# A change to a kernel

A Trainium2 kernel in raw Bass. Each change is traced through the code before it is run; then its result is given, and at the end why.

## The inputs

From the reference program:

~~~python
D_MODEL = 1024
BATCH = 1
SEQ = 256
DEPTH = 2
DEC_BATCH = 8
DEC_SEQ = 4
PAST_LEN = 2048
PAGE_SIZE = 128
POOL_WINDOWS = (2, 4, 8, 16)
N_POOL_GROUPS = len(POOL_WINDOWS)
POOL_GROUP = D_MODEL // 8
POOL_W = N_POOL_GROUPS * POOL_GROUP
POOL_STATE = max(POOL_WINDOWS) - 1
ATT_GROUPS = ((128, 1), (512, 4), (2048, 16))
N_ATT_GROUPS = len(ATT_GROUPS)
HEAD_DIM = 64
HEADS_PER_GROUP = D_MODEL // 128
N_ATT_HEADS = N_ATT_GROUPS * HEADS_PER_GROUP
GROUP_W = HEADS_PER_GROUP * HEAD_DIM
QKV_W = N_ATT_GROUPS * GROUP_W
ATT_OUT_W = GROUP_W
N_BRANCH = 2
IN_COLS = POOL_W + 3 * QKV_W + N_BRANCH * D_MODEL
Q_BLOCK = 128
ALIBI_MAX = 8.0
D_FF = ((8 * D_MODEL // 3 + 255) // 256) * 256
N_EXPERTS = 8
TOP_K = 2
D_FF_EXPERT = 7 * D_MODEL // 2
MOE_BLOCK_ROWS = 512
N_DENSE = (DEPTH + 1) // 2
N_MOE = DEPTH // 2
RMS_EPS = 1e-6
NEG_INF = -1e30
kernel_name = 'hybrid_pool_dilated_attn_decoder_step'
~~~

## The kernel

This version passes the check below. Parts that the changes do not touch are left out, as marked.

~~~python
import numpy as np
from contextlib import ExitStack
import concourse.bass as bass
from concourse import mybir
from concourse.alu_op_type import AluOpType as ALU
F32 = mybir.dt.float32
I32 = mybir.dt.int32
U32 = mybir.dt.uint32
F32R = mybir.dt.float32r
ACT = mybir.ActivationFunctionType
AX = mybir.AxisListType
PART = 128
D = 1024
KT = D // PART
SEQ, DB, DS = 256, 8, 4
NS = DB * DS
T = SEQ + NS
LAYERS = 2
H, HD, G = 8, 64, 3
GW = H * HD
J = GW // PART
QKV = G * GW
HEADS = G * H
QUAD = 32
POOL_W = 512
PG = POOL_W // PART
# ... lines 27 to 34 left out
NE, FE = 8, 3584
ET = FE // PART
# ... lines 37 to 39 left out
CH = 2048
# ... lines 41 to 43 left out
HB = 2
BH = DB // HB
ROWS = BH * DS * H
TT = ((0, 128), (128, 128), (256, 32))
SLOTS = 96
SB = SLOTS // QUAD
BLOCKS = 3
EW = (384, 512)
EA = (0, EW[0])
EXTRA = NE * (BLOCKS - 1)
ITEMS = NE + EXTRA
LOW, HIGH = 41216, 11984
SLOPES = np.exp2(-8.0 * np.arange(1, G * H + 1) / (G * H)).astype(np.float32).reshape(G, H)
def shape_constants():
# ... lines 58 to 61 left out
    keys = np.arange(SEQ)[None, :]
    for at, g, d in ((0, 0, 2 * p - keys), (SEQ, 0, 2 * p + 1 - keys), (2 * SEQ, 1, 2 * (p - f)), (2 * SEQ + PART, 2, 2 * (p - f))):
# ... lines 64 to 78 left out
        for half in range(HB):
# ... lines 80 to 108 left out
V_LOADS = value_loads()
GATE_AHEAD = 16
def chunk_kinds():
    steps = ["W" if kind == "G" else "C" for kind, _ in V_LOADS]
    keys = ["C"] * (N_CACHE // 2)
    keys.insert(GATE_AHEAD, steps[0])
    return ["W"] * N_IN + keys + steps[1:] + ["W"] * (KT + N_DENSE)
class Tally:
    def __init__(self, sem, layer, before=0):
        self.sem, self.layer, self.before = sem, layer, before
    def at(self, L, n):
        return self.before + L * self.layer + n
class Banks:
    def __init__(self):
        self.where, self.uses, self.turn = {}, [0] * 8, {}
    def put(self, name, pool=tuple(range(8))):
        n = self.turn.get(pool, 0)
        self.turn[pool] = n + 1
# ... lines 127 to 129 left out
KPOOL, SS_BANKS, O_BANKS, UPOOL, UKPOOL = (0, 1, 2, 3), (5, 6), (7, 6), (0, 1, 2, 3, 4), ((6, 7), (7,))
def prompt_units():
    return [(j, qt) for j in range(J) for qt in range(2)]
UNITS = prompt_units()
NU = len(UNITS)
# ... lines 135 to 172 stand in the diff
for _i in range(3):
    AFTER[16 + 2 * _i] = [("bc", 4 * _i + _x) for _x in range(4)]
    AFTER.setdefault(KEY_FACTORS_AT[_i], []).extend([("bc", 12 + 4 * _i + _x) for _x in range(4)])
ROW_TILES = {31: [("kt", 0), ("vt", 0)], 32: [("vt", 1)], 34: [("kt", 1)], 35: [("kt", 2), ("vt", 2)]}
for _n, _kinds in ROW_TILES.items():
# ... lines 178 to 181 left out
def section_pre():
    js = [(("x", tt, 0), None) for tt in range(3)] + [(("gain", 0), None)]
    return js + [(("x", tt, 1), None) for tt in range(3)]
# ... lines 185 to 187 left out
    if i == 0:
        return [("pb", 0), ("pb", 1), ("ab", 0), ("ab", 1)]
    return [(name, 2 * i + x) for x in range(2) for name in ("pb", "ab")]
def key_jobs(at):
# ... lines 192 to 198 stand in the diff
def section_attention():
    js = [(("u", c), (4, 5, 6, 7)) for c in range(PG)]
    for n in range(36):
        if n == 2:
            js.append((("ssq", 0), (3,)))
        if n in (2, 14):
            js.append((("hs", n // 12), SUMS))
        js.append((column_job(n), SIX))
        js += [(job, SIX) for job in AFTER.get(n, [])]
        if n == SCORES_AT:
            js += [(("S", 0, he), SUMS) for he in range(2)]
    for v in range(NU + 1):
        if v + 1 < NU:
            js += [(("S", v + 1, he), UPOOL) for he in range(2)]
        js += key_jobs(2 * v)
        if v >= 1:
            js.append((("O", v - 1), UPOOL))
# ... lines 216 to 222 stand in the diff
            js.append(((f"g{gate % 2}", gate // 2 * 2 + x), SIX))
            if (gate, x) == (KT - 1, 1):
                js.append((("ex", 1), KPOOL))
        if gate == 0:
            js += [(("pt", 1), KPOOL), (("pn", 1), KPOOL)]
        elif gate == EX0_GATE:
            js.append((("ex", 0), KPOOL))
    for i in range(KT // 2):
        js += [(job, None) for job in branch_tiles(i)]
    js += [(("wo", c), (c,)) for c in range(KT)]
    return js
def section_dense():
    js = [(("ssq", 1), None)]
# ... lines 236 to 238 left out
def section_moe_prep():
    js = [(("rl", 0), (0,))] + [(("xt", tt, hf), (1, 2, 3, 4, 5, 7)) for hf in range(2) for tt in range(3)]
# ... lines 241 to 243 left out
GATE_BANKS, UP_BANKS, PAIR, FOUR, ALL = (0, 1, 2), (3, 4, 5), (6, 7), (6, 7, 4, 5), tuple(range(8))
# ... lines 245 to 250 left out
def section_moe_item(before, ahead, extra=False):
    js = [(("eg", 0, r), GATE_BANKS) for r in range(SB)]
# ... lines 253 to 261 left out
        b.turn, start = {}, list(b.uses)
# ... lines 263 to 269 left out
N_CACHE = 2 * HB * (1 + 2 * BH)
# ... lines 271 to 274 left out
N_LAYER = N_ATT + N_DENSE
N_EXPERT = 4 * KT + ET // 2
def expert_chunks():
    size = [4 * EW[c // (2 * KT)] if c < 4 * KT else CH for c in range(N_EXPERT)]
    at, out, held = 0, [], []
    for c in list(range(N_EXPERT)) * 2:
        n = size[c] // UNIT
        assert at + n <= UNITS_HELD
        last = max([i for i, (a, k) in enumerate(held) if a < at + n and at < a + k], default=None)
# ... lines 284 to 286 left out
        at = (at + n) % UNITS_HELD
    assert at == 0
    return out
E_CHUNKS = expert_chunks()
E_SEMS = N_EXPERT // 2
C_CACHE, C_MERGE, C_UP, C_DOWN = N_IN, N_IN + N_CACHE, N_ATT, N_ATT + N_UP
assert N_LAYER % RING == 0 and N_EXPERT % E_SEMS == 0
N_SMALL = 7
R_CHOSEN, R_GAP = 17, 18
RPAD = 32
U_STORES = 1 + DB
KINDS = chunk_kinds()
C_OF = [c for c, kind in enumerate(KINDS) if kind == "W"]
W_OF = {c: w for w, c in enumerate(C_OF)}
NW_LAYER, NW_ATT = len(C_OF), sum(kind == "W" for kind in KINDS[:N_ATT])
NW = NW_LAYER + NW_ATT
# ... lines 303 to 309 stand in the diff
    return sum(DMAS[c] for c in range(n) if c % RING == s)
def build(nc, io):
    plans = plan([("pre", section_pre()), ("att", section_attention()), ("dense", section_dense())])
    pre_uses = plans["pre"][2]
    layer_uses = [a + b for a, b in zip(plans["att"][2], plans["dense"][2])]
    moe_start = [p + l + a for p, l, a in zip(pre_uses, layer_uses, plans["att"][2])]
    mplans = plan([("prep", section_moe_prep() + section_four(0, UP_BANKS)), ("first", section_moe_item(False, True)),
                   ("steady", section_moe_item(True, True)), ("last", section_moe_item(True, False)),
                   ("extra", section_moe_gather() + section_moe_item(False, False, True))])
    ctx = ExitStack()
    with ctx:
        sem = lambda name: ctx.enter_context(nc.semaphore(name))
        low_part = ctx.enter_context(nc.sbuf_tensor("low_part", [PART, LOW], F32))
# ... lines 323 to 325 left out
        def take(n, at=None):
# ... lines 327 to 330 left out
        def view(at, *shape):
            n = int(np.prod(shape))
            assert at + n <= LOW or LOW <= at and at + n <= LOW + HIGH, (at, n)
            flat = low_part[:, at:at + n] if at < LOW else high_part[:, at - LOW:at - LOW + n]
            if len(shape) == 1:
                return flat
            names = "abcd"[:len(shape)]
            kw = {names[i]: shape[i] for i in range(1, len(shape))}
            return flat.rearrange(f"p ({' '.join(names)}) -> p {' '.join(names)}", **kw)
# ... lines 340 to 345 left out
        def strided(base, skip, *dims):
            return bass.AP(base.tensor, base.offset + skip, [list(base.ap[0])] + [list(d) for d in dims])
# ... lines 348 to 374 left out
        router = view(take(KT * RPAD), KT, RPAD)
        router_bias = view(take(NE), NE)
# ... lines 377 to 394 left out
        qT, kT = view(q_at, 12, T), view(k_at, 12, T)
# ... lines 396 to 412 left out
        q_one_at = strips_at + 12 * ROWS
# ... lines 414 to 422 left out
        cacheT = [[view(ws_at + 2 * CH * free_half[L] + GW * i, J, 128) for i in range(CACHE_SLOTS)] for L in range(LAYERS)]
        keysT = [[view(ws_at + 2 * CH * free_half[L] + CH * i, BH, 4, 4, QUAD) for i in range(2)] for L in range(LAYERS)]
# ... lines 425 to 489 left out
        def expert_chunk(c):
            at, n, _ = E_CHUNKS[c]
# ... lines 492 to 500 left out
        router_zeroed = sem("router_pad_zeroed")
        router_scaled = sem("router_gains_applied")
        rows_copied = sem("router_rows_copied")
# ... lines 504 to 510 stand in the diff
        ident_loaded = sem("identity_loaded")
        x_loaded = [sem(f"x_columns_loaded{hf}") for hf in range(2)]
        half_loaded = sem("half_chunk_loaded")
# ... lines 514 to 516 left out
        sq_sum = Tally(sem("squares_added"), 2 * (KT - 1))
        gate_scaled = Tally(sem("gate_scaled"), 2 * KT)
        gate_ready = Tally(sem("gate_ready"), 2 * KT)
        hs_biased = Tally(sem("head_sums_biased"), 2)
        head_root = Tally(sem("head_root_ready"), 2)
# ... lines 522 to 526 left out
        gain_ready = Tally(sem("gain_ready"), 2)
        sq_ready = Tally(sem("squares_ready"), 16)
        rstd_ready = Tally(sem("rstd_ready"), 2)
        xn_ready = Tally(sem("xn_ready"), KT)
        win_ready = Tally(sem("window_ready"), 1 + 2 + 3 + 4)
        mean_ready = Tally(sem("mean_ready"), 2 * PG)
        hsq_ready = Tally(sem("head_squares_ready"), 24)
        hrstd_ready = Tally(sem("head_rstd_ready"), 2)
# ... lines 535 to 541 stand in the diff
        mh_ready = Tally(sem("merged_high_ready"), KT)
        ml_ready = Tally(sem("merged_low_ready"), KT)
        hh_ready = sem("hidden_high_ready")
        silu_ready = sem("up_silu_ready")
# ... lines 546 to 549 left out
        router_loaded = sem("router_loaded")
        max_ready = Tally(sem("max_ready"), 16)
        exp_ready = Tally(sem("exp_ready"), 16)
        rden_ready = Tally(sem("rden_ready"), 16)
        p_ready = Tally(sem("probs_ready"), 16 - 2 * ACT_SCALED)
        p_first = Tally(sem("first_probs_ready"), 2 * ACT_SCALED)
        scored = Tally(sem("cache_chunk_scored"), (NQ - 1) * HB)
        s_max = Tally(sem("s_max_ready"), HB)
        s_exp = Tally(sem("s_exp_ready"), HB)
        s_rden = Tally(sem("s_rden_ready"), HB)
        s_p = Tally(sem("s_probs_ready"), HB)
        merged_ready = Tally(sem("merged_ready"), KT)
# ... lines 562 to 589 left out
            def wait_full(self, e, job):
                b, u = self.where[job]
                e.wait_ge(full[b], self.base(b) + u + 1)
# ... lines 593 to 621 left out
        def wait_cache_slot(e, L, S, m):
            q = m // BH - CACHE_SLOTS // BH
            if q >= 0:
                half, n = q // NQ, q % NQ
                if n == NQ - 1:
                    S.wait_full(e, ("ss", half))
                else:
                    e.wait_ge(scored.sem, scored.at(L, half * (NQ - 1) + n + 1))
        def through_items(e, item):
            for i in range(NE):
                item(i, i, "first" if i == 0 else "steady" if i < NE - 1 else "last")
        def through_extras(e, item, at_end=None):
            e.wait_ge(flags_ready, 1)
            items = e.value_load(flags_i[0:1, 2, EXTRA - 1:EXTRA], min_val=NE, max_val=ITEMS)
            with e.If(items > NE):
                with e.Fori(0, EXTRA) as x:
                    flag = e.value_load(flags_i[0:1, 0, bass.ds(x, 1)], min_val=0, max_val=1)
                    seq = e.value_load(flags_i[0:1, 1, bass.ds(x, 1)], min_val=NE, max_val=ITEMS - 1)
                    with e.If(flag > 0):
# ... lines 641 to 661 stand in the diff
        def _(e):
            e.dma_start(ident, io["const_a"][:, 0:PART]).then_inc(ident_loaded, 16)
            def columns(w, a):
                return w.rearrange("(k p) n -> p k n", p=PART)[:, :, a:a + 256]
            for hf in range(2):
                for tt, (a, n) in enumerate(TT):
                    src = io["x_prompt"][0, a:a + n, :] if tt < 2 else io["x_sample"].rearrange("b t d -> (b t) d")
                    half = slice(D // 2 * hf, D // 2 * (hf + 1))
                    e.dma_start(x_raw[0:n, tt, half], src[:, half]).then_inc(x_loaded[hf], 16)
                k = slice(KT // 2 * hf, KT // 2 * (hf + 1))
                e.dma_start(view(slot(0), KT, 256)[:, k], columns(io["w_in"][0], 0)[:, k])\
                    .then_inc(loaded[0] if hf else half_loaded, 16)
            def send(L, c, parts):
                assert len(parts) == DMAS[c]
                before = L * N_LAYER + c - RING
                if before >= 0:
                    L0, c0 = divmod(before, N_LAYER)
                    if KINDS[c0] == "W":
# ... lines 680 to 689 stand in the diff
                for c in range(N_IN):
                    if (L, c) == (0, 0):
                        continue
                    send(L, c, [(view(slot(c), KT, 256), columns(io["w_in"][L], 256 * c))])
                    if (L, c) == (0, RING - 1):
                        e.dma_start(view(const_at + PART, const_end - const_at - PART), io["const_a"][:, PART:])\
                            .then_inc(tables_loaded, 16)
# ... lines 697 to 706 stand in the diff
                        dst = view(slot(c), BH, 4, 128)
                        src = src.rearrange("(k s) b (i d) -> i s b k d", k=4, i=4)
                        send(L, c, [(dst[QUAD * i:QUAD * (i + 1)], src[i]) for i in range(4)])
                    else:
                        send(L, c, [(view(slot(c), BH, 512), src)])
                c = C_CACHE
                keys = [("K", q) for q in range(HB * NQ)]
                keys.insert(GATE_AHEAD, V_LOADS[0])
                for kind, n in keys + V_LOADS[1:]:
# ... lines 716 to 725 left out
                for i in range(KT // 2):
                    send(L, c, [(view(slot(c), KT, 256), columns(io["w_out"][L], 256 * i))])
                    c += 1
                assert c == N_ATT
            def send_dense():
                for i in range(FT // 2):
                    for b, name in enumerate(("w1_dense", "w3_dense")):
                        c = C_UP + 2 * i + b
                        send(0, c, [(view(slot(c), KT, 256), columns(io[name][0], 256 * i))])
                w2 = io["w2_dense"][0].rearrange("(f p) n -> p f n", p=PART)
# ... lines 736 to 741 stand in the diff
            e.dma_start(view(moe_const_at, 128 * (1 + SB) + 3 + SB), io["const_m"]).then_inc(moe_small, 16)
            e.wait_ge(lo_ready, NW)
            e.wait_ge(v_stored, LAYERS * 16 * len(K_STORES))
            e.wait_ge(u_stored, LAYERS * 16 * U_STORES)
# ... lines 746 to 748 left out
            def send_item(ex, seq):
                down = io["we_down"][0, ex].rearrange("(f p) n -> p f n", p=PART)
                for c in range(N_EXPERT):
# ... lines 752 to 755 left out
                    if c < 4 * KT:
                        g, b, k = c // (2 * KT), c // KT % 2, c % KT
                        dst, src = expert_chunk(c), io[("we_gate", "we_up")[b]][0, ex, 128 * k:128 * (k + 1), 4 * EA[g]:4 * EA[g] + n]
                    else:
                        i = c - 4 * KT
                        dst, src = expert_chunk(c).rearrange("p (f n) -> p f n", f=2), down[:, 2 * i:2 * i + 2, :]
                    e.dma_start(dst, src).then_inc(expert_loaded[c % E_SEMS], 16)
# ... lines 763 to 781 left out
        def _(e):
# ... lines 783 to 793 left out
            def turn(out, in_, inc=None):
# ... lines 795 to 836 left out
            def attention(L):
# ... lines 838 to 890 left out
                def scores(v):
                    j, qt = UNITS[v]
                    for he in range(2):
                        S.wait_free(e, ("S", v, he))
                    for g in range(G):
                        at, w = BLOCK_AT[g], BLOCK_W[g]
                        for he in range(2):
                            p = slice(64 * he, 64 * he + 64)
                            keys = kT[p, 4 * g + j, 0:SEQ]
                            mm(S.ps(("S", v, he))[:, at:at + w], tile_tokens(qT[p, 4 * g + j, 0:SEQ], qt),
                               tile_tokens(keys, qt) if g else keys, True, True,
                               full[S.bank(("S", v, he))] if g == G - 1 else None)
# ... lines 903 to 953 left out
                def values(v):
# ... lines 955 to 957 left out
                    for he in range(2):
                        S.wait_read(e, ("T", v, he))
# ... lines 960 to 971 left out
                def release(n):
                    if n == NT - 1 or TILES[n + 1][0] != TILES[n][0]:
                        done.append(raw_used)
                def turn_cache(half, n):
                    job = ("kT", half, n)
                    tile = cache_tile(0, half, n)
                    S.wait_free(e, job)
                    for j in range(J):
                        turn(S.ps(job)[:, 128 * j:128 * (j + 1)], tile[:, 128 * j:128 * (j + 1)],
                             full[S.bank(job)] if j == J - 1 else None)
                    release(n)
# ... lines 983 to 990 stand in the diff
                               q_all[:, 4 * g + j].rearrange("p b t h -> p (b t h)"), kT[:, 4 * g + j, SEQ:T],
                               g == 0 and j == 0, False, mixed=True)
# ... lines 993 to 1002 stand in the diff
                            _, _, g, b, t = TILES[n]
                            inc = None
                            if (j, b) == (J - 1, BH - 1):
# ... lines 1006 to 1012 stand in the diff
                    e.wait_ge(s_p.sem, s_p.at(L, half + 1))
                    for name, lo, n in (("pt", 0, 128), ("pn", 128, NS)):
                        job = (name, half)
                        S.wait_free(e, job)
                        for g in range(G):
                            turn(S.ps(job)[0:n, 128 * g:128 * (g + 1)], s_probs[half][:, g, lo:lo + n],
                                 full[S.bank(job)] if g == G - 1 else None)
                def key_steps_at(at):
                    for kind, half, n in KEY_STEPS[at]:
                        if kind == "turn":
                            turn_cache(half, n)
                            continue
# ... lines 1025 to 1031 stand in the diff
                        scores(v + 1)
                    key_steps_at(2 * v)
                    if v == 1:
                        S.wait_read(e, ("vt", 2, 2))
                    if v >= 1:
                        values(v - 1)
                    key_steps_at(2 * v + 1)
                    if v < NU:
                        turn_probs(v)
                key_steps_at(KEY_SLOTS)
# ... lines 1042 to 1048 left out
                def cache_values(v):
                    half = v // NQ
                    job = ("OS", half)
                    if v % NQ == 0:
                        S.wait_free(e, job)
                        S.wait_read(e, ("pt", half))
                        S.wait_read(e, ("pn", half))
                        for g in range(G):
                            mm(S.ps(job), sp_new[half][0:NS, g, :], v_tok[0:NS, 2, g, :], g == 0, False, mixed=True)
                    for n in range(v % NQ * BH, (v % NQ + 1) * BH):
                        _, _, g, b, t = TILES[n]
                        tile = cache_tile(1, half, n)
                        p = sp_all[half][:, b, :] if g == 0 else sp_one[half][:, g - 1, DS * b + t, :]
                        last = n == NT - 1
# ... lines 1063 to 1183 left out
            def item(i, seq, kind):
                I = item_sec(seq, kind)
                ahead = kind in ("first", "steady")
                rows = xe_all[:, 0 if kind == "extra" else i]
# ... lines 1188 to 1198 left out
                def combine(name, tt):
                    for x in range(4):
                        I.wait_free(e, (name, tt, x))
                    for a in range(2):
                        for r in range(SB):
                            for x in range(4):
                                p, job, last = slice(QUAD * x, QUAD * (x + 1)), (name, tt, x), (a, r) == (1, SB - 1)
# ... lines 1206 to 1219 left out
                def four_outputs(i):
# ... lines 1221 to 1223 left out
                    for f in (2 * i, 2 * i + 1):
                        for r in range(SB):
                            job, last = ("ed", r // 2), f == ET - 1 and r in (1, 2)
# ... lines 1227 to 1231 left out
                for k in range(KT):
# ... lines 1233 to 1236 left out
                    if kind == "steady" and i == 4:
                        item_sec(0, "first").wait_read(e, ("xa", 1, k))
# ... lines 1239 to 1275 left out
        def _(e):
            def copy(S, job, out, in_):
                S.wait_full(e, job)
                S.freed(e.activation(out, in_, ACT.Copy), job)
# ... lines 1280 to 1285 left out
            def raw_high(L, k):
                e.activation(xn_split[:, 0, k, :], xT[:, k, :], ACT.Copy, scale=gain[:, k:k + 1]).then_inc(xh_ready.sem, 1)
            def first_halves(h):
# ... lines 1289 to 1293 left out
                e.activation(w_split[0][:, 0, half], view(slot(0), CH)[:, half], ACT.Copy).then_inc(first_high if h == 0 else hi_ready, 1)
            def split_high(L, w):
                c, gw = C_OF[w], L * NW_LAYER + w
                wait_chunk(e, L, c)
                if gw >= SRING:
                    e.wait_ge(split_used, gw - SRING + 1)
                e.activation(w_split[gw % SRING][:, 0, :], view(slot(c), CH), ACT.Copy).then_inc(hi_ready, 1)
            at = 0
            for name in ("norm_attn", "norm_ffn", "pool_scale"):
                src = io[name].rearrange("l (k p) -> (l k) p", p=PART)
                e.dma_start(gain_raw[at:at + src.shape[0], :], src).then_inc(gains_loaded, 16)
                at += src.shape[0]
            for name in ("q_norm", "k_norm"):
# ... lines 1307 to 1315 stand in the diff
                a, n = TT[tt]
                job = ("x", tt, hf)
                copy(pre, job, xT[:, 4 * hf:4 * hf + 4, a:a + n], pre.ps(job).rearrange("p (k t) -> p k t", k=4)[:, :, 0:n])
            def attention(L):
# ... lines 1320 to 1347 left out
                def scale(u):
                    e.wait_ge(rden_ready.sem, rden_ready.at(L, u + 1))
                    e.activation(probs[u % 4], probs[u % 4], ACT.Copy, scale=stats[:, 32 + u:33 + u]).then_inc(p_first.sem, 1)
                for n in range(37):
# ... lines 1352 to 1368 left out
                    for job in AFTER.get(c, []):
                        if job[0] == "vt":
                            _, g, tt = job
                            count = TT[tt][1]
                            copy(S, job, v_tok[0:count, tt, g, :], S.ps(job)[0:count])
                def cache_copies(at):
                    for kind, half, n in KEY_STEPS[at]:
                        if kind == "turn":
                            m = half * NT + n
                            wait_cache_slot(e, L, S, m)
                            copy(S, ("kT", half, n), cacheT[L][m % CACHE_SLOTS],
                                 S.ps(("kT", half, n)).rearrange("p (j m) -> p j m", j=J))
                scale(0)
                scale(1)
                for v in range(NU + 1):
                    for he in range(2):
                        cache_copies(2 * v + he)
                        if v + 1 < NU:
                            soften(2 * (v + 1) + he)
                    if v < NU:
                        for he in range(2):
                            copy(S, ("T", v, he), probsT[he], S.ps(("T", v, he)))
# ... lines 1391 to 1405 stand in the diff
                    split_high(L, W_MERGE + n + 1)
                    for x in range(2):
                        job = (f"g{n % 2}", n // 2 * 2 + x)
# ... lines 1409 to 1411 left out
                        if (n, x) == (KT - 1, 1):
                            S.wait_read(e, ("ex", 1))
                            e.activation(branch_split[1][:, 0], attT, ACT.Copy).then_inc(bh_ready.sem, 1)
                    if n == 0:
                        place_probs(e, L, S, 1)
                    elif n == 2:
                        S.wait_read(e, ("yp", PG - 1))
                        e.activation(branch_split[0][:, 0], poolT, ACT.Copy).then_inc(bh_ready.sem, 1)
# ... lines 1420 to 1435 left out
            def merge_high(e, L, c):
                e.wait_ge(merged_ready.sem, merged_ready.at(L, c + 1))
                e.activation(merged_split[0][:, c, :], merged[:, c, :], ACT.Copy).then_inc(mh_ready.sem, 1)
# ... lines 1439 to 1443 left out
            def place_probs(e, L, S, half):
                job = ("pt", half)
                S.wait_full(e, job)
                e.wait_ge(zeroed.sem, zeroed.at(L, 4))
                ps = S.ps(job)
                e.activation(sp_all[half].rearrange("p b r -> p (b r)"), ps[:, 0:128], ACT.Copy)
                for g in (1, 2):
                    one = view(sp_at[half] + ROWS + 512 * (g - 1), 512)
# ... lines 1452 to 1454 left out
            def ffn():
# ... lines 1456 to 1458 left out
                def hidden_high(f):
                    S.wait_read(e, ("fb", f))
                    e.activation(hid_split[:, 0, f, :], hid[f % 4], ACT.Copy).then_inc(hh_ready, 1)
# ... lines 1462 to 1534 left out
        def _(e):
            def copy(S, job, out, in_):
                S.wait_full(e, job)
                S.freed(e.tensor_copy(out, in_), job)
            def split_low(L, w):
                c, gw = C_OF[w], L * NW_LAYER + w
                e.wait_ge(hi_ready, gw + 1)
                s = w_split[gw % SRING]
                e.tensor_tensor(s[:, 1, :], view(slot(c), CH), s[:, 0, :].bitcast(F32), ALU.subtract).then_inc(lo_ready, 1)
# ... lines 1544 to 1598 left out
            def attention(L):
# ... lines 1600 to 1615 left out
                def mean(g):
                    steps = sum(range(1, g + 2))
                    e.wait_ge(win_ready.sem, win_ready.at(L, steps))
# ... lines 1619 to 1629 left out
                def biased(u):
                    v, he = u // 2, u % 2
# ... lines 1632 to 1646 left out
                rows = 0
                for n in range(37):
# ... lines 1649 to 1672 left out
                    for job in AFTER.get(c, []):
# ... lines 1674 to 1693 left out
                        elif kind == "kt":
                            count = TT[job[2]][1]
                            if rows >= K_HOMES:
                                e.wait_ge(k_stored[rows % K_HOMES], 16 * (L * (len(K_STORES) // K_HOMES) + rows // K_HOMES))
                            copy(S, job, k_tok[rows % K_HOMES][0:count], S.ps(job)[0:count])
                            rows += 1
                    if factors_first and splits:
                        split_low(L, n // 2 + 3)
                    if c in MEAN_AT:
                        mean(MEAN_AT.index(c))
                    if c == SCORES_AT:
# ... lines 1705 to 1711 stand in the diff
                    wait_cache_slot(e, L, S, BH * q)
                    e.transpose(keysT[L][q % 2].rearrange("p b k x s -> p (b k x s)"), view(slot(c), CH))\
                        .then_inc(keys_turned.sem, 1)
                for v in range(NU + 1):
                    for he in range(2):
                        if v + 1 < NU:
                            biased(2 * (v + 1) + he)
                        if he == 1 and v + 1 < NU:
                            inverted(2 * (v + 1))
                        for q in TURNED_AHEAD[2 * v + he]:
# ... lines 1722 to 1727 stand in the diff
                            for i in range(K_HOMES):
                                e.wait_ge(k_stored[i], 16 * (len(K_STORES) // K_HOMES) * (L + 1))
                        copy(S, ("O", v - 1), tile_tokens(attT[:, j, 0:SEQ], qt),
                             S.ps(("O", v - 1))[:, 0:128])
                def softmax_bias(half):
                    job = ("ss", half)
                    S.wait_full(e, job)
                    s = S.ps(job)[:, 0:G * 160].rearrange("p (g k) -> p g k", g=G)
                    p = s_probs[half]
                    e.tensor_tensor(p[:, :, 0:128], s[:, :, 0:128], bias_old, ALU.add)
                    S.freed(e.tensor_tensor(p[:, :, 128:160], s[:, :, 128:160], bias_new[:, half], ALU.add), job)
                    S.wait_read(e, job)
                    e.tensor_reduce(stats[:, half:half + 1], p.rearrange("p g k -> p (g k)"), AX.X, ALU.max, negate=True)\
                        .then_inc(s_max.sem, 1)
                def softmax_scale(half):
                    e.wait_ge(s_exp.sem, s_exp.at(L, half + 1))
                    e.reciprocal(stats[:, 32 + half:33 + half], stats[:, 16 + half:17 + half]).then_inc(s_rden.sem, 1)
                    e.wait_ge(s_rden.sem, s_rden.at(L, half + 1))
                    flat = s_probs[half].rearrange("p g k -> p (g k)")
                    e.tensor_scalar(flat, flat, stats[:, 32 + half:33 + half], None, ALU.mult).then_inc(s_p.sem, 1)
                def new_probs(half):
                    copy(S, ("pn", half), sp_new[half][0:NS], S.ps(("pn", half))[0:NS, 0:G * 128].rearrange("p (g r) -> p g r", g=G))
                def own_columns(half):
                    S.wait_full(e, ("OS", half))
                    S.freed(e.tensor_tensor(o_own, own_head, S.ps(("OS", half)), ALU.mult), ("OS", half))
                def sample_out(half):
# ... lines 1754 to 1768 stand in the diff
                    e.wait_ge(bh_ready.sem, bh_ready.at(L, b + 1))
                    e.tensor_tensor(branch_split[b][:, 1], src, branch_split[b][:, 0].bitcast(F32), ALU.subtract)\
                        .then_inc(bl_ready.sem, 1)
                def merge_low(c):
# ... lines 1773 to 1775 left out
                for n in range(KT):
                    if n == EX0_GATE:
                        own_columns(0)
                    split_low(L, W_MERGE + n + 1)
# ... lines 1780 to 1865 left out
            steps = {"n": 0}
            def step(instruction, wait=True):
                instruction.then_inc(route, 1)
                steps["n"] += 1
                if wait:
                    e.wait_ge(route, steps["n"])
            P.wait_full(e, ("lt", 0))
            e.wait_ge(router_loaded, 32)
# ... lines 1874 to 1927 left out
            def one_hots_of_four(q):
                for tt in range(3):
                    e.tensor_tensor(onehot[q][:, tt, :].rearrange("p (x r s) -> p x r s", x=4, r=SB),
                                    strided(places, 0, (0, 4), (128, SB), (1, QUAD)),
                                    strided(slot_of, tt * ITEMS + 4 * q, (1, 4), (0, SB), (0, QUAD)), ALU.is_equal).then_inc(m_hot, 1)
# ... lines 1933 to 2036 left out
        def _(e):
            e.memset(router, 0.0).then_inc(router_zeroed, 1)
# ... lines 2039 to 2050 left out
            def attention(L):
                S = att_sec(L)
                e.dma_start(stateraw[0:DB * STATE, :], io["state_pool"][L].rearrange("b s c -> (b s) c")).then_inc(state_loaded, 16)
                e.dma_start(v_tok[:, 0, 2, 0:3 * PART], io["spread"]).then_inc(spread_loaded, 16)
                e.dma_start(w_pool, io["w_pool"][L].rearrange("g c d -> c g d")).then_inc(wpool_loaded, 16)
                e.dma_start(io["pool_sample"][L, :, 0:STATE - DS, :], io["state_pool"][L, :, DS:STATE, :]).then_inc(copied, 16)
                add_squares(L, 0)
                if L == 1:
                    e.wait_ge(router_loaded, 32)
# ... lines 2060 to 2064 left out
                e.dma_start(io["pool_prompt"][L, 0], utok[0][0:STATE, :]).then_inc(u_stored, 16)
# ... lines 2066 to 2071 left out
                for g in range(PG):
                    src = uflat[:, g, :]
                    if g >= 1:
                        e.wait_ge(mean_ready.sem, mean_ready.at(L, 2 * g))
                    for s in range(g + 1):
# ... lines 2077 to 2082 left out
                        src = dst
                i = 0
                for n in sorted(ROW_TILES):
                    for kind, g, tt in (job for job in AFTER[n] if job[0] in ("kt", "vt")):
# ... lines 2087 to 2090 left out
                        elif (g, tt) != (0, 0):
# ... lines 2092 to 2094 left out
                e.memset(view(strips_at, 12 * ROWS + 2 * J * BH * DS * 32), 0.0).then_inc(zeroed.sem, 1)
                def scale(u):
                    e.wait_ge(rden_ready.sem, rden_ready.at(L, u + 1))
                    e.tensor_scalar(probs[u % 4], probs[u % 4], stats[:, 32 + u:33 + u], 1.0,
# ... lines 2099 to 2108 stand in the diff
                    e.memset(view(a + ROWS, 1024), 0.0).then_inc(zeroed.sem, 1)
                e.memset(stats[:, 46:47], 0.0).then_inc(zeroed.sem, 1)
                e.wait_ge(zeroed.sem, zeroed.at(L, 4))
                for c in range(KT):
                    if c == 0:
                        S.wait_full(e, ("ss", 1))
# ... lines 2115 to 2124 left out
            def store_rows(L, g, tt, kv, rows, signal):
# ... lines 2126 to 2134 left out
                e.dma_start(dst, rows[0:n, :]).then_inc(signal, 16)
# ... lines 2136 to 2153 left out
            e.dma_start(slotT.rearrange("p e t -> p (e t)"),
                        bass.AP(slot_scratch.tensor, slot_scratch.offset, [[0, PART], [1, NE * T]])).then_inc(slots_back, 16)
# ... lines 2156 to 2162 left out
def kernel(**inputs):
# ... lines 2164 to 2169 left out
    io = {n[3:]: nc.dram_tensor(n, a.shape, mybir.dt.from_np(a.dtype), kind="ExternalInput").ap() for n, a in arrays.items()}
    for name, shape in _OUTS:
        io[name] = nc.dram_tensor("out_" + name, shape, F32, kind="ExternalOutput").ap()
# ... lines 2173 to 2175 left out
~~~

## The check

Each version is built for the chip and then run in the instruction-level simulator with its race detector on. The run must end, and the outputs must be finite and agree with the reference within bounds. A version can fail by a data race, a semaphore race, a deadlock, NaN or inf, wrong values, a read of memory that it has not written, or a refusal by the build. The simulator fills memory that was never written with NaN and refuses most reads of bytes that still belong to an earlier tile.

## Change 1, to the kernel above

~~~diff
--- before.py
+++ after.py
@@ -135,38 +135,40 @@
 BLOCK_AT, BLOCK_W = (0, 256, 384), (256, 128, 128)
 ACT_SCALED = 2
 K_STORES = [(g, tt) for g in range(G) for tt in range(3) if (g, tt) != (0, 0)]
+KEY_TYPES = [(0, None)] + [(g, t) for t in range(DS) for g in (1, 2)]
+def by_quarters(n):
+    return KEY_TYPES[n][0] == 1
 def cache_tiles():
-    out = [(0, b, 0, b, None) for b in range(BH)]
-    for g in (1, 2):
-        for t in range(DS):
-            out += [(1 + DS * (g - 1) + t, b, g, b, t) for b in range(BH)]
-    return out
+    return [(n, b, g, b, t) for n, (g, t) in enumerate(KEY_TYPES) for b in range(BH)]
 TILES = cache_tiles()
 NT = len(TILES)
 NQ = NT // BH
 CACHE_SLOTS = 8
 KEY_SLOTS = 2 * (NU + 1)
-KEYS_FROM = (2, 12)
+KEYS_FROM = 3
+ROWS_AT = 4
+QUARTERS_AT = (0, (KEYS_FROM + NQ - 2) // 2)
 def key_steps():
     out = [[] for _ in range(KEY_SLOTS + 1)]
-    for half, first in enumerate(KEYS_FROM):
-        for n in range(BH):
-            out[first + n // 2].append(("turn", half, n))
-        for n in range(NQ):
-            out[min(first + 2 + n, KEY_SLOTS)].append(("score", half, n))
+    for q in range(HB * NQ):
+        half, n = divmod(q, NQ)
+        at = KEYS_FROM + q
+        out[min(at, KEY_SLOTS)].append(("score", half, n))
+        for b in range(BH if not by_quarters(n) else 0):
+            out[min(at - 2 + b // 2, KEY_SLOTS)].append(("turn", half, BH * n + b))
+    for steps in out[:KEY_SLOTS]:
+        steps.sort()
+    last = out[KEY_SLOTS]
+    score = [x for x in last if x[0] == "score"]
+    turn = [x for x in last if x[0] == "turn"]
+    assert len(score) == 3 and len(turn) == BH
+    out[KEY_SLOTS] = [score[0], turn[0], turn[1], score[1], turn[2], turn[3], score[2]]
     return out
 KEY_STEPS = key_steps()
-def turned_ahead():
-    out = [[] for _ in range(KEY_SLOTS)]
-    for at, steps in enumerate(KEY_STEPS[:KEY_SLOTS]):
-        out[at - 1] += [HB_NQ for kind, half, n in steps if kind == "score" and n for HB_NQ in (half * NQ + n,)]
-    out[KEY_SLOTS - 1].append(KEY_STEPS[KEY_SLOTS][0][1] * NQ + KEY_STEPS[KEY_SLOTS][0][2])
-    return out
-TURNED_AHEAD = turned_ahead()
-LAST_TURNED = range(TURNED_AHEAD[-1][-1] + 1, HB * NQ)
+TURNED_AHEAD = [[NQ * half + n for kind, half, n in KEY_STEPS[at + 1] if kind == "score" and by_quarters(n)]
+                for at in range(KEY_SLOTS)]
 SCORES_AT = 32
 K_HOMES = 4
-PT_AFTER = 15
 EX0_GATE = 4
 AFTER = {5: [("ut", 0)], 7: [("ut", 1)], 9: [("st", 0)], 33: [("yp", c) for c in range(PG)]}
 KEY_FACTORS_AT = (27, 28, 30)
@@ -192,7 +194,7 @@
     out = []
     for kind, half, n in KEY_STEPS[at]:
         if kind == "turn":
-            out.append((("kT", half, n), UKPOOL[half]))
+            out.append((("kT", half, n), UKPOOL[half] if at < KEY_SLOTS else KPOOL))
         elif n == 0:
             out.append((("ss", half), (SS_BANKS[half],)))
     return out
@@ -216,7 +218,7 @@
         js += key_jobs(2 * v + 1)
         if v < NU:
             js += [(("T", v, he), UPOOL) for he in range(2)]
-    js += [(("pt", 0), KPOOL), (("pn", 0), KPOOL)]
+    js += key_jobs(KEY_SLOTS) + [(("pt", 0), KPOOL), (("pn", 0), KPOOL)]
     js += [(("OS", half), (O_BANKS[half],)) for half in range(HB)]
     for gate in range(KT):
         for x in range(2):
@@ -303,7 +305,7 @@
 CACHE_ORDER = {c: n for n, c in enumerate(c for c, kind in enumerate(KINDS) if kind == "C")}
 CACHE_CHUNK = list(CACHE_ORDER)
 W_MERGE, W_BRANCH, W_OUT, W_UP, W_DOWN = N_IN, N_IN + KT, N_IN + 3 * KT // 2, NW_ATT, NW_ATT + N_UP
-QUARTERED = [c for c, n in CACHE_ORDER.items() if n < HB * NQ and n % NQ]
+QUARTERED = [c for c, n in CACHE_ORDER.items() if n < HB * NQ and by_quarters(n % NQ)]
 DMAS = [4 if c in QUARTERED else 1 for c in range(N_IN + N_CACHE + KT)] + [2] * (KT // 2) + [1] * (KT // 2 + N_DENSE)
 assert len(DMAS) == N_LAYER
 def dmas_until(n, s):
@@ -504,7 +506,7 @@
         rms_done = sem("token_rms_ready")
         rstd_done = sem("token_rstd_ready")
         raw_used = sem("cache_chunk_used")
-        keys_turned = Tally(sem("key_chunk_turned"), HB * (NQ - 1))
+        keys_turned = Tally(sem("key_chunk_turned"), HB * DS)
         hi_ready = sem("chunk_high_ready")
         lo_ready = sem("chunk_low_ready")
         split_used = sem("split_chunk_used")
@@ -535,7 +537,7 @@
         xh_ready = Tally(sem("xn_high_ready"), 16)
         xl_ready = Tally(sem("xn_low_ready"), 16)
         zeroed = Tally(sem("sample_tiles_zeroed"), 4)
-        rows_placed = Tally(sem("query_rows_placed"), 8 * HB)
+        rows_placed = Tally(sem("query_rows_placed"), 16 * HB)
         quarters_placed = Tally(sem("query_quarters_placed"), 16 * HB)
         bh_ready = Tally(sem("branches_high_ready"), 2)
         bl_ready = Tally(sem("branches_low_ready"), 2)
@@ -641,21 +643,34 @@
                         item(x, seq, "extra")
                 if at_end is not None:
                     at_end()
+        def new_queries(half):
+            return qT.rearrange("p (g j) t -> p g j t", g=G)[:, :, :, SEQ + 16 * half:SEQ + 16 * (half + 1)]
         def place_queries(e, L, half):
-            src = qT.rearrange("p (g j) t -> p g j t", g=G)[:, :, :, SEQ + 16 * half:SEQ + 16 * (half + 1)]
             rows = q_all.rearrange("p (g j) b t h -> p g j (b t) h", g=G)
             for he in range(2):
                 p = slice(64 * he, 64 * he + 64)
                 for j in range(J):
-                    e.tensor_copy(rows[p, :, j, :, 2 * j + he], src[p, :, j, :]).then_inc(rows_placed.sem, 1)
-                e.wait_ge(rows_placed.sem, rows_placed.at(L, 8 * half + 4 * he + 4))
-        def place_quarters(e, half):
-            src = qT.rearrange("p (g j) t -> p g j t", g=G)[:, 1:G, :, SEQ + 16 * half:SEQ + 16 * (half + 1)]
+                    e.tensor_copy(rows[p, :, j, :, 2 * j + he], new_queries(half)[p, :, j, :]).then_inc(rows_placed.sem, 1)
+                e.wait_ge(rows_placed.sem, rows_placed.at(L, 16 * half + 4 * he + 4))
+        def place_far(e, L, half):
+            for he in range(2):
+                p = slice(64 * he, 64 * he + 64)
+                one = view(q_one_at + J * BH * DS * 32, J * BH * DS * 32)[p, :]
+                for j in range(J):
+                    e.tensor_copy(strided(one, j * BH * DS * 32 + 2 * j + he, (128, BH), (32 + H, DS)),
+                                  new_queries(half)[p, 2, j, :].rearrange("p (b t) -> p b t", b=BH)).then_inc(rows_placed.sem, 1)
+                e.wait_ge(rows_placed.sem, rows_placed.at(L, 16 * half + 4 * he + 12))
+        def wait_quarters(e, L, half):
+            if half == 0:
+                e.wait_ge(zeroed.sem, zeroed.at(L, 1))
+            else:
+                e.wait_ge(scored.sem, scored.at(L, NQ - 1))
+        def place_quarters(copy, half, he):
             for j in range(J):
-                one = view(q_one_at, 2 * J * BH * DS * 32)[QUAD * j:QUAD * (j + 1), :]
-                for x in range(4):
-                    e.activation(strided(one, x * BH * DS * 32 + 2 * j + x // 2, (J * BH * DS * 32, 2), (128, BH), (32 + H, DS)),
-                                 src[QUAD * x:QUAD * (x + 1), :, j, :].rearrange("p g (b t) -> p g b t", b=BH), ACT.Copy)\
+                one = view(q_one_at, J * BH * DS * 32)[QUAD * j:QUAD * (j + 1), :]
+                for x in (2 * he, 2 * he + 1):
+                    copy(strided(one, x * BH * DS * 32 + 2 * j + he, (128, BH), (32 + H, DS)),
+                         new_queries(half)[QUAD * x:QUAD * (x + 1), 1, j, :].rearrange("p (b t) -> p b t", b=BH))\
                         .then_inc(quarters_placed.sem, 1)
         block = ctx.enter_context(nc.Block())
         @block.sync
@@ -680,10 +695,11 @@
                         e.wait_ge(lo_ready, L0 * NW_LAYER + W_OF[c0] + 1)
                     elif c0 in QUARTERED:
                         half, n = divmod(CACHE_ORDER[c0], NQ)
-                        e.wait_ge(keys_turned.sem, keys_turned.at(L0, half * (NQ - 1) + n))
+                        e.wait_ge(keys_turned.sem, keys_turned.at(L0, half * DS + (n + 1) // 2))
                     else:
                         kv, half, n = CACHE_ORDER[c0] // (HB * NQ), CACHE_ORDER[c0] // NQ % HB, CACHE_ORDER[c0] % NQ
-                        e.wait_ge(raw_used, L0 * HB * (NQ + 1) + (HB + half * NQ + n if kv else half) + 1)
+                        rows = NQ - DS
+                        e.wait_ge(raw_used, L0 * HB * (rows + NQ) + (HB * rows + half * NQ + n if kv else half * rows + n // 2) + 1)
                 for dst, src in parts:
                     e.dma_start(dst, src).then_inc(loaded[c % RING], 16)
             def send_attention(L):
@@ -697,10 +713,10 @@
                 def send_cache(c):
                     kv, half, n = CACHE_ORDER[c] // (HB * NQ), CACHE_ORDER[c] // NQ % HB, CACHE_ORDER[c] % NQ
                     b0 = half * BH
-                    if n == 0:
+                    g, t = KEY_TYPES[n]
+                    if g == 0:
                         src = io["cache_kv_g0"][L, b0:b0 + BH, :, kv].rearrange("b m h d -> m b (h d)")
                     else:
-                        g, t = 1 + (n - 1) // DS, (n - 1) % DS
                         src = io[f"cache_kv_g{g}"][L, b0:b0 + BH].rearrange(
                             "b (m r) v h d -> m r b v (h d)", r=DIL[g])[:, t, :, kv]
                     if c in QUARTERED:
@@ -736,6 +752,9 @@
                 for i in range(N_DOWN):
                     send(0, C_DOWN + i, [(view(slot(C_DOWN + i), 2, D), w2[:, 2 * i:2 * i + 2, :])])
             send_attention(0)
+            e.wait_ge(router_zeroed, 1)
+            e.dma_start(router[:, :, 0:NE], io["router_w"][0].rearrange("(k p) n -> p k n", p=PART)).then_inc(router_loaded, 16)
+            e.dma_start(router_bias, bass.AP(io["router_b"].tensor, io["router_b"].offset, [[0, PART], [1, NE]])).then_inc(router_loaded, 16)
             send_dense()
             send_attention(1)
             e.wait_ge(split_used, NW_LAYER + W_OUT)
@@ -983,8 +1002,7 @@
                 def score_new(half):
                     job = ("ss", half)
                     S.wait_free(e, job)
-                    e.wait_ge(rows_placed.sem, rows_placed.at(L, 8 * (half + 1)))
-                    e.wait_ge(quarters_placed.sem, quarters_placed.at(L, 16 * (half + 1)))
+                    e.wait_ge(rows_placed.sem, rows_placed.at(L, 16 * half + 8))
                     for g in range(G):
                         for j in range(J):
                             mm(S.ps(job)[:, 160 * g + 128:160 * (g + 1)],
@@ -993,10 +1011,14 @@
                 def score_chunk(q):
                     half, n0 = q // NQ, q % NQ * BH
                     job = ("ss", half)
-                    if n0:
-                        e.wait_ge(keys_turned.sem, keys_turned.at(L, half * (NQ - 1) + q % NQ))
+                    quarters = by_quarters(q % NQ)
+                    if quarters:
+                        e.wait_ge(quarters_placed.sem, quarters_placed.at(L, 16 * (half + 1)))
+                        e.wait_ge(keys_turned.sem, keys_turned.at(L, half * DS + (q % NQ + 1) // 2))
                     else:
-                        for n in range(BH):
+                        if n0:
+                            e.wait_ge(rows_placed.sem, rows_placed.at(L, 16 * (half + 1)))
+                        for n in range(n0, n0 + BH):
                             S.wait_read(e, ("kT", half, n))
                     for j in range(J):
                         for n in range(n0, n0 + BH):
@@ -1006,7 +1028,7 @@
                                 inc = full[S.bank(job)] if n == NT - 1 else scored.sem
                             qs = (q_all[:, j, b].rearrange("p t h -> p (t h)") if g == 0
                                   else q_one[:, 4 * (g - 1) + j, DS * b + t, :])
-                            keys = keysT[L][q % 2][:, b, :, j, :] if n0 else cacheT[L][(BH * q + b) % CACHE_SLOTS][:, j, :]
+                            keys = keysT[L][q % 2][:, b, :, j, :] if quarters else cacheT[L][(BH * q + b) % CACHE_SLOTS][:, j, :]
                             mm(S.ps(job)[32 * b:32 * b + 32, 160 * g:160 * g + 128], qs, keys, False,
                                (n0 + BH, j) == (NT, J - 1), inc, mixed=True)
                 def turn_s_probs(half):
@@ -1025,7 +1047,7 @@
                         if n == 0:
                             score_new(half)
                         score_chunk(half * NQ + n)
-                        if half * NQ + n == PT_AFTER:
+                        if (half, n) == (1, NQ - 2):
                             turn_s_probs(0)
                 for v in range(NU + 1):
                     if v + 1 < NU:
@@ -1307,9 +1329,6 @@
                 for he in range(2):
                     e.dma_start(gain_raw[at:at + LAYERS, 64 * he:64 * he + 64], io[name]).then_inc(gains_loaded, 16)
                 at += LAYERS
-            e.wait_ge(router_zeroed, 1)
-            e.dma_start(router[:, :, 0:NE], io["router_w"][0].rearrange("(k p) n -> p k n", p=PART)).then_inc(router_loaded, 16)
-            e.dma_start(router_bias, bass.AP(io["router_b"].tensor, io["router_b"].offset, [[0, PART], [1, NE]])).then_inc(router_loaded, 16)
             e.wait_ge(ones_set, 3)
             e.activation(warm, eps, ACT.Sqrt)
             def turned_x(tt, hf):
@@ -1391,15 +1410,14 @@
                     if v + 1 < ACT_SCALED:
                         for he in range(2):
                             scale(2 * (v + 1) + he)
-                    if v == 1:
-                        e.wait_ge(zeroed.sem, zeroed.at(L, 1))
-                        place_quarters(e, 0)
-                    if v == NU - 2:
-                        S.wait_full(e, ("ss", 0))
-                        place_quarters(e, 1)
+                    if v in QUARTERS_AT:
+                        half = QUARTERS_AT.index(v)
+                        wait_quarters(e, L, half)
+                        place_quarters(lambda out, in_: e.activation(out, in_, ACT.Copy), half, 0)
                 e.wait_ge(v_stored, 16 * len(K_STORES) * (L + 1))
+                split_high(L, W_MERGE)
+                cache_copies(KEY_SLOTS)
                 sample_exp(e, L, 0)
-                split_high(L, W_MERGE)
                 place_probs(e, L, S, 0)
                 sample_exp(e, L, 1)
                 for n in range(KT):
@@ -1705,7 +1723,6 @@
                         biased(0)
                         biased(1)
                 def turn_keys(q):
-                    half, n = q // NQ, q % NQ
                     c = CACHE_CHUNK[q]
                     wait_chunk(e, L, c)
                     e.wait_ge(split_used, L * NW_LAYER + W_MERGE)
@@ -1722,6 +1739,10 @@
                             turn_keys(q)
                     if v + 1 < NU:
                         inverted(2 * (v + 1) + 1)
+                    if v in QUARTERS_AT:
+                        half = QUARTERS_AT.index(v)
+                        wait_quarters(e, L, half)
+                        place_quarters(e.tensor_copy, half, 1)
                     if v >= 1:
                         j, qt = UNITS[v - 1]
                         if v == 1:
@@ -1754,15 +1775,11 @@
                     at = SEQ + 16 * half
                     copy(S, ("ex", half), attT[:, :, at:at + 16], S.ps(("ex", half))[:, 0:64].rearrange("p (j s) -> p j s", j=J))
                 e.wait_ge(v_stored, 16 * len(K_STORES) * (L + 1))
-                for q in LAST_TURNED:
-                    turn_keys(q)
-                    if q == LAST_TURNED[0]:
-                        softmax_bias(0)
-                    elif q == LAST_TURNED[1]:
-                        softmax_scale(0)
-                        split_low(L, W_MERGE)
-                    elif q == LAST_TURNED[2]:
-                        new_probs(0)
+                split_low(L, W_MERGE)
+                turn_keys(HB * NQ - 2)
+                softmax_bias(0)
+                softmax_scale(0)
+                new_probs(0)
                 softmax_bias(1)
                 softmax_scale(1)
                 def branch_low(b, src):
@@ -2099,10 +2116,14 @@
                                     ALU.mult, ALU.mult).then_inc(p_ready.sem, 1)
                 e.wait_ge(zeroed.sem, zeroed.at(L, 1))
                 place_queries(e, L, 0)
+                place_far(e, L, 0)
                 for u in range(2 * ACT_SCALED, 2 * NU):
                     scale(u)
+                    if u == 2 * ROWS_AT + 1:
+                        e.wait_ge(scored.sem, scored.at(L, 1))
+                        place_queries(e, L, 1)
                 S.wait_full(e, ("ss", 0))
-                place_queries(e, L, 1)
+                place_far(e, L, 1)
                 S.wait_read(e, ("O", NU - 1))
                 e.wait_ge(v_stored, 16 * len(K_STORES) * (L + 1))
                 for a in sp_at:
~~~

### Trace

1. The hunks in order.
- Constants: `KEY_TYPES` orders chunks as group 0, then (1,t),(2,t) alternating. `KEYS_FROM = 3`, a new `key_steps`, and `TURNED_AHEAD` limited to quartered chunks.
- `key_jobs`: PSUM pool KPOOL for late turns. `section_attention`: `key_jobs(KEY_SLOTS)` is added.
- `QUARTERED`: group 1 only. Tallies: `keys_turned` 8 per layer, `rows_placed` 32, `quarters_placed` 32.
- Helpers: `place_queries`, `place_far`, `wait_quarters`, `place_quarters`.
- `send`: release counts. `send_cache`: group and time from `KEY_TYPES`. Router loads move from the scalar queue to the sync queue.
- PE: `score_new`, `score_chunk`, time of `turn_s_probs`.
- ACT: half of the quarters, late `cache_copies`. DVE: the other half, `turn_keys(HB*NQ-2)`. GpSimd: `place_far`, earlier `place_queries(1)`.

2. Schedule by hand. J=4, NU=8, KEY_SLOTS=18, NQ=9, NT=36. KEY_TYPES: n=0 is g0; n=1,3,5,7 are g1; n=2,4,6,8 are g2. Scores: q at slot min(3+q,18). q=0 at 3, q=8 at 11, q=9 at 12, q=14 at 17, q=15,16,17 at 18. Turns for q not quartered at slots at-2 and at-1: q=0 at 1,2; q=2 at 3,4; q=8 at 9,10; q=9 at 10,11; q=11 (n=2) at 12,13; q=13 at 14,15; q=15 (n=6) at 16,17; q=17 (at=20) at 18 and min(19,18)=18. Slot 18 has three scores and four turns, so the assertion `len(score) == 3 and len(turn) == BH` holds. Scores there are n=6,7,8, giving score 6, turns 32,33, score 7, turns 34,35, score 8.

3. Does the sort keep each turn before its use? "score" sorts before "turn", so at slot 3 q=0 is scored, then q=2 turned. Slot 10 holds half 0 (n=7, q=7) score and turns for q=9. q=8's turns end at slot 10: at=11, so slots 9 and 10. Slot 10 sorts score(0,7), turn(0,34),(0,35), turn(1,0),(1,1). Slot 11: score(0,8), then turn(1,2),(1,3). Score q=9 falls in slot 12. The order is sound.

4. `TURNED_AHEAD[at]` takes slot at+1 scores with n odd. q=1 at slot 4 gives 3; q=3 at 6 gives 5; q=5 gives 7; q=7 gives 9; q=10 (n=1, slot 13) gives 12; q=12 gives 14; q=14 (slot 17) gives 16; q=16 (slot 18) gives index 17. The last index 17 therefore contains q=16, since `KEY_STEPS[18]` contains ("score",1,7) and `by_quarters(7)` is true. DVE's loop `for q in TURNED_AHEAD[2 * v + he]` runs v=0..8, he=0,1, hence index 17 at v=8, he=1. Later DVE calls `turn_keys(HB * NQ - 2)`, q=16. Is q=16 turned twice?

5. The loop's bound: the context line shows `for v in range(NU + 1):` with `for q in TURNED_AHEAD[2 * v + he]: turn_keys(q)`. In the earlier code the list also had KEY_SLOTS entries, with index 17 non-empty, so index 17 is visited. UNITS has J*2=8 entries, so NU+1=9 and KEY_SLOTS=18. The hunk's own context line `turn_keys(q)` stands directly under that loop, with no filter. So q=16 is turned at v=8 and again in the tail.

6. What does the second turn do? `turn_keys` waits on the chunk being loaded (already met), on `split_used` (already met) and on `wait_cache_slot(e, L, S, BH * q)`: m=64, 16-2=14, half 1, n=5, so `scored` at 8+6=14 (already met). Nothing in it waits for q=16's own score. It then writes `keysT[L][16 % 2]`, buffer 0, and increments `keys_turned` again.

7. Who reads buffer 0 then? PE in slot 18: `score_chunk(16)` waits for `keys_turned.at(L, 1*4 + (7+1)//2)` = 8 in layer 0. Increments by DVE: q=1,3,5,7 give 4; q=10,12,14 give 7; the first q=16 gives 8. PE may then read `keysT[0][0]`. DVE meanwhile passes `("O", 7)`, `v_stored`, `split_low(L, W_MERGE)` and transposes into the same bytes. `split_low` waits on ACT's `split_high(L, W_MERGE)`, which precedes `cache_copies(KEY_SLOTS)`; it does not depend on PE's score of q=16. No wait orders PE's read against that second write: a data race in SBUF.

8. The source side too. `send` frees a quartered slot when `keys_turned` reaches `half * DS + (n + 1) // 2`; for q=16 that is 8. The sync queue may reload that ring slot after the first turn, while the second turn still reads `view(slot(c), CH)`.

9. Counts across layers. `Tally(..., HB * DS)` expects 8 per layer; the code gives 9. Layer 1's q=1 waits for 8+1=9, which layer 0's extra increment already meets, so PE could read before its turn. That is a later consequence.

10. Remaining places: could anything stop earlier? Query rows: `place_queries(1)` waits `scored` 1, after q=0 has read `q_all`; `score_new(0)` read it earlier in PE order, and matmuls complete in program order by the Trainium skill's TensorE page. `rows_placed`: 8, 16, 24, 32 in one engine's order; `score_new(1)` waits 24, far scores 16 and 32. Those match.

11. Does GpSimd's late `place_far(1)` deadlock with PE? It follows scale(15), which needs DVE's `inverted(15)` at v=6. PE first needs 32 for q=11, in slot 14 at v=7. DVE at v=6 turns q=10, waiting for ("ss",0) full from slot 11. ACT's soften(15) follows copies of slot 13, which PE issues at v=6. No cycle closes.

12. Quarters: `QUARTERS_AT` = (0, 5). Half 1 waits `scored` 8, which is q=7, the last group-1 chunk of half 0, in slot 10 at v=5. ACT and DVE each add 8, so 16 per half agrees with PE's wait. `place_far` writes the second half of the strips on other bytes. The lambda's `e.activation` and `e.tensor_copy` both return an instruction for `then_inc`.

13. Releases: `rows = NQ - DS` = 5 per half; n//2 for 0,2,4,6,8 gives 0..4. TILES changes its first field per chunk, so one release each: consistent. The router loads wait `router_zeroed` on the sync queue, and GpSimd sets it first.

14. Slot 18 on PE: turns 32,33 need cacheT slots (36+32)%8=4,5, with wait for scored q=15 (17-2), which slot 18 scores first. ACT copies after `split_high`; no cycle appears.

15. Weighing: the doubled turn of q=16 follows from printed lines on every schedule, and its write is unordered against PE's score of q=16 as well as its read against the ring reload. Layer 0 reaches it before the shifted counts of layer 1 matter. Wrong values from the rewrite are unlikely, because it usually writes the same bytes, but the race detector should report the pair. The forecast is a data race on `keysT[0][0]`, or on the ring slot behind it.

Verdict before the run: it fails with a data race (chance of passing: 7 in 100).

### Result

The version failed with a data race.

~~~text
RaceCondition: Single-core race (core 0)
WRITE(low_part) without proper synchronization with prior op READ(low_part) which is PE instruction #1727, but this WRITE is only synchronized with PE instructions through #1702.
Prior Instruction I-3715 :  PE Matmult wait:S[key_chunk_turned]>=8 out=[dt.float32@psum_set+3232:[[4096, 32], [1, 128]]] in=[dt.float32@low_part_set+14336:[[41216, 128], [128, 4], [1, 32]], dt.float32@high_part_set+7624:[[11984, 128], [1, 32]]] start_tensor_calc=False stop_tensor_calc=False tile_size=(128, 32) tile_position=(0, 0) 
Current Instruction I-19826 : DVE StreamTranspose wait:S[cache_chunk_scored]>=14 out=[dt.float32@low_part_set+14336:[[41216, 128], [1, 2048]]] in=[dt.float32@low_part_set+4096:[[41216, 128], [1, 2048]]]  update:S[key_chunk_turned]++1
~~~

## Trying a fix

Steps 4 to 7 hold: DVE I-19826 is the tail's second turn of q=16, overwriting 14336 beneath PE #1727. Its `scored` wait of 14 covers only q=14. One turn must remain. Separately, `turn_s_probs(0)` precedes the last turns ACT awaits before `sample_exp`, a likely deadlock.

~~~diff
--- before.py
+++ after.py
@@ -1048,5 +1048,5 @@
                             score_new(half)
                         score_chunk(half * NQ + n)
-                        if (half, n) == (1, NQ - 2):
+                        if (half, n) == (1, NQ - 1):
                             turn_s_probs(0)
                 for v in range(NU + 1):
@@ -1777,5 +1777,4 @@
                 e.wait_ge(v_stored, 16 * len(K_STORES) * (L + 1))
                 split_low(L, W_MERGE)
-                turn_keys(HB * NQ - 2)
                 softmax_bias(0)
                 softmax_scale(0)
~~~

`TURNED_AHEAD[17]` alone now turns q=16, giving eight `keys_turned` increments per layer. Moving `turn_s_probs(0)` behind score 8 lets PE issue turns 34 and 35 before it waits on `s_p`; ACT can finish `cache_copies(KEY_SLOTS)` and likely signal `s_exp`. The order also matches the plan, where `pt` follows all `kT` jobs. Layer 1 and the left-out lines after slot 18 were never reached and remain the risk. Chance of passing: 80 in 100.

The patched version passed the check.

The run confirms that the two hunks together pass, though not on a chip. No run tested the `turn_s_probs(0)` move alone, and that it prevents a deadlock rests on the left-out `sample_exp`. In the cause, "covers only q=14" is false: 8+6 covers the scores up to q=14. The patch cures the race and gives up turning the first half's probabilities between the late scores. Leaving q=16 out of `TURNED_AHEAD[17]` and keeping the tail's call was another place to mend the race; no run tried it.

## Why change 1 failed

Two engines are ordered only by semaphores (the Trainium skill's architecture page). Before the change `LAST_TURNED` began one past the last chunk in `TURNED_AHEAD`, so nothing was turned twice. Second rule: an engine must not wait for a result that needs its own later work.

On a chip the rewrite alone normally stores equal bytes, but the surplus count and the early slot release are real, and the wait cycle would hang it.

The trace in hindsight. The forecast was right, decided by steps 4 to 7.

Step 14 is false where it says "no cycle appears". PE called `turn_s_probs(0)` after score (1,7), before turns 34 and 35, while ACT must copy both before `sample_exp(e, L, 0)`. That cycle was missed, though it rests on the left-out body of `sample_exp` and no run showed it. The patched version moves the call behind those turns.

The trace's further faults, the ring reload in step 8 and the ninth increment in step 9, disappear with the deleted call; the message reports neither as the fault. Step 8 rests partly on the unprinted ring size.

To carry over. When a lookahead list is rebuilt and its leftover loop becomes a hand-written call, list every index both paths issue and compare with the tally. When work moves to a late slot, trace each engine's order around the waits issued between its parts.
